# A change to a kernel

A Trainium2 kernel in Tile. Each change is traced through the code before it is run; then its result is given, and at the end why.

## The inputs

From the reference program:

~~~python
D_MODEL = 1024
BATCH = 1
SEQ = 512
DEPTH = 2
N_EVEN = (DEPTH + 1) // 2
N_ODD = DEPTH // 2
CHUNK = 64
EPS = 1e-6
RET_HEADS = 4
RET_DV = D_MODEL // 2 // RET_HEADS
RET_DK = RET_DV
ROPE_BASE = 10000.0
GLA_HEADS = 4
GLA_DV = D_MODEL // 2 // GLA_HEADS
GLA_DK = GLA_DV // 2
GLA_RANK = 16
GLA_TAU = 16.0
AB_SIZES = (RET_HEADS * RET_DK, RET_HEADS * RET_DK, RET_HEADS * RET_DV, RET_HEADS * RET_DV,
            GLA_HEADS * GLA_DK, GLA_HEADS * GLA_DK, GLA_HEADS * GLA_DV, GLA_HEADS * GLA_DV,
            GLA_RANK)
AB_IN = sum(AB_SIZES)
HGRN_DK = 128
HGRN_HEADS = D_MODEL // HGRN_DK
HGRN_DV = D_MODEL // HGRN_HEADS
C_IN = 4 * D_MODEL
D_FF = ((8 * D_MODEL // 3 + 255) // 256) * 256
N_EXPERTS = 8
TOP_K = 2
EXPERT_FF = 7 * D_MODEL // 2
OUT_SCALE = (2 * DEPTH) ** -0.5
DEPTH_2 = 1
N_HEADS_A = 8
HEAD_DIM_A = 64
ROPE_DIM_A = HEAD_DIM_A // 4
NOPE_DIM_A = HEAD_DIM_A - ROPE_DIM_A
KV_RANK = 128
IDX_HEADS = 8
IDX_DIM = 32
IDX_ROPE_DIM = IDX_DIM // 4
def setup_inputs(seed=0):
    out = dict(first_inputs(seed))
    for name, value in second_inputs(seed + 1).items():
        if name != "x":
            out[name + "_2"] = value
    return out
def setup_inputs(seed=0):
    import zlib
    import numpy as np
    out = dict(_drawn_inputs(seed))
    spreads = {}
    factors = {'gla_b_a2': 3.263,
     'ret_norm_g': 5.399,
     'gla_norm_g': 6.493,
     'hgrn_lb_logits': 6.296,
     'hgrn_norm_g': 4.775,
     'g_mix_2': 3.223,
     'g_kv_2': 7.817,
     'g_out_a_2': 8.0,
     'g_out_b_2': 8.0,
     'g_ffn_2': 5.864}
    for name, (base, spread) in spreads.items():
        noise = np.random.default_rng([zlib.crc32(name.encode()), seed]).standard_normal(out[name].shape)
        drawn = base * np.exp(spread * noise) if base else spread * noise
        out[name] = jnp.asarray(drawn.astype(out[name].dtype))
    for name, factor in factors.items():
        out[name] = (out[name] * factor).astype(out[name].dtype)
    return out
~~~

## The kernel

This version passes the check below. Parts that the changes do not touch are left out, as marked.

~~~python
import math
from contextlib import ExitStack, nullcontext
from itertools import chain
from types import SimpleNamespace
import numpy as np
import concourse.bass as bass
import concourse.tile as tile
from concourse import mybir
F = mybir.dt.float32
FR = mybir.dt.float32r
BF = mybir.dt.bfloat16
U8 = mybir.dt.uint8
U32 = mybir.dt.uint32
I32 = mybir.dt.int32
OP = mybir.AluOpType
AF = mybir.ActivationFunctionType
AX = mybir.AxisListType
PSUM = bass.MemoryType.PSUM
DRAM = bass.MemoryType.DRAM
S = 512
D = 1024
NT = 4
ND = 8
NE = 8
CAP = 152
OVR = 384
# ... lines 27 to 42 left out
def _constants():
# ... lines 44 to 47 left out
    for l in range(7):
        h = 1 << l
        mid = (p // (2 * h)) * 2 * h + h
        right = p >= mid
# ... lines 52 to 57 left out
    for l in range(7):
        h = 1 << l
        same = (p[:, None] // (2 * h)) == (p[None, :] // (2 * h))
        later = (p // h) % 2 == 1
        masks.append(np.tile((same & ~later[:, None])[:, later], (1, NT)))
    c["lmask"] = np.concatenate(masks, 1).astype(np.float32)
    dec = np.zeros((128, 4, 4, 128), np.float64)
    for h in range(4):
        lg = math.log1p(-(2.0 ** (-5.0 - h)))
# ... lines 67 to 77 left out
    first = [0] + list(range(16, 40, 8)) + list(range(40, 56, 4)) + list(range(56, 64))
# ... lines 79 to 82 left out
    c["iota_cap"] = np.tile(np.arange(CAP, dtype=np.float32), (128, 1))
    c["iota8"] = np.tile(np.arange(8, dtype=np.float32), (128, 1))
    c["lowtri"] = np.concatenate([(p[:, None] < p[None, :]).astype(np.float32), np.ones((128, 128), np.float32)], 1)
    return c
class K:
    def __init__(self, tc, ctx, a):
        self.tc, self.nc, self.ctx, self.a = tc, tc.nc, ctx, a
        self.consts = ctx.enter_context(tc.tile_pool(name="consts", bufs=1, reuse_waits="tile"))
        self.wraw = ctx.enter_context(tc.tile_pool(name="wraw", bufs=3, reuse_waits="tile"))
        self.wsp = ctx.enter_context(tc.tile_pool(name="wsp", bufs=2, reuse_waits="tile"))
        self.small = ctx.enter_context(tc.tile_pool(name="small", bufs=2, reuse_waits="tile"))
        self.resid = ctx.enter_context(tc.tile_pool(name="resid", bufs=1, reuse_waits="tile"))
        self._c = {}
        self.ident = self.const("ident", [128, 128])
    def const(self, name, shape=None, dt=F, src=None, bufs_pool=None):
        if name in self._c:
            return self._c[name]
        src = self.a[name] if src is None else src
        t = (bufs_pool or self.consts).tile(list(shape or src.shape), dt, name="c_" + name)
        self.nc.sync.dma_start(t, src)
# ... lines 103 to 115 stand in the diff
        return pool.tile([128, 2048], FR, name="wh"), pool.tile([128, 2048], low, name="wl")
    def raw_tile(self):
        self.nraw += 1
        return self.raws[self.nraw % len(self.raws)].tile([128, 2048], F, name="wraw")
    def bcast(self, pool, ap1d, n, name, bufs=None):
# ... lines 121 to 123 left out
    def wload(self, ap, n):
        nc = self.nc
        raw = self.raw_tile()
        nc.sync.dma_start(raw[:, :n] if len(ap.shape) == 2 else raw[:, :n].rearrange("p (a b) -> p a b", a=ap.shape[1]), ap)
        wh, wl = self.wsp_tiles(FR)
# ... lines 129 to 131 left out
    def mm3(self, out, ah, al, bh, bl, start, stop):
        mm = self.nc.tensor.matmul
        mm(out, ah, bh, start=start, stop=False)
        mm(out, ah, bl, start=False, stop=False)
        mm(out, al, bh, start=False, stop=stop)
# ... lines 137 to 153 left out
    def new_ss(self, parts, name="ssq"):
        self.ss = self.small.tile([128, NT, parts], F, name=name)
# ... lines 156 to 159 left out
    def sum_ss(self, ss):
        tot = self.small.tile([128, NT], F, name="rmss")
        self.nc.vector.tensor_reduce(tot, ss, axis=AX.X, op=OP.add)
        return tot
    def rstd(self, tot):
        ms = self.small.tile([128, NT], F, name="rmms")
        self.nc.vector.tensor_scalar(ms, tot, 1.0 / D, EPS, op0=OP.mult, op1=OP.add)
        return self.rsqrt(ms, NT)
# ... lines 168 to 173 left out
        ps = psum.tile([128, S], F, name="tr", bufs=2)
# ... lines 175 to 178 left out
    def to_fm(self, psum, src, nd, xh, xl, g=None):
        nc = self.nc
        for d in range(nd):
            ps = psum.tile([128, S], F, name="tr", bufs=2)
            for t in range(NT):
                nc.tensor.transpose(ps[:, t * 128:(t + 1) * 128], src[:, t, d * 128:(d + 1) * 128], self.ident)
            if g is None:
                nc.scalar.activation(xh[:, d], ps, AF.Copy)
                nc.vector.tensor_sub(xl[:, d], ps, xh[:, d].bitcast(F))
            else:
                nc.scalar.activation(xh[:, d], ps, AF.Copy, scale=g[:, d:d + 1])
                nc.vector.scalar_tensor_tensor(xl[:, d], ps, g[:, d:d + 1], xh[:, d].bitcast(F),
                                               op0=OP.mult, op1=OP.subtract)
# ... lines 192 to 199 left out
    def fm_steps(self, w, psum, xh, xl, evac, nd=ND, cols=256, n=S, tag="mm", bufs=4):
        wh, wl = (t[:, :nd * cols].rearrange("p (d c) -> p d c", d=nd) for t in w)
# ... lines 202 to 209 left out
    def lin_fm(self, psum, ap, xh, xl, evac, nd=ND, cols=256, n=S):
        for _ in self.fm_steps(self.wload(ap, nd * cols), psum, xh, xl, evac, nd, cols, n):
            pass
    def tm_steps(self, w, psum, xh, xl, evac, nd=ND, cols=256, tag="mm", bufs=4):
        wh, wl = (t[:, :nd * cols].rearrange("p (d c) -> p d c", d=nd) for t in w)
# ... lines 215 to 224 left out
    def lin_tm(self, psum, ap, xh, xl, evac, nd=ND, cols=256):
        for _ in self.tm_steps(self.wload(ap, nd * cols), psum, xh, xl, evac, nd, cols):
            pass
    def fill_steps(self, jobs, psum, xh, xl, then=None, bufs=2):
        aps = [j[1] for j in jobs if not callable(j)] + [then]
        at = 0
# ... lines 231 to 247 left out
            ps = psum.tile([128, 4, 128], F, name="mm", bufs=4)
# ... lines 249 to 253 left out
            ps = psum.tile([128, 4, 128], F, name="mm", bufs=4)
# ... lines 255 to 261 left out
    def gated_tile(self, work, psum, kq, exps, heads, v, o_out, nxt, fill, pace):
# ... lines 263 to 268 left out
        ps = psum.tile([128, NT, nh], F, name="mm", bufs=4)
# ... lines 270 to 272 left out
        for hi in range(nh):
            acc = work.tile([128, 4, 128], F, name=f"acc{hi}", bufs=1)
# ... lines 275 to 277 left out
            far.append(work.tile([128, 6, 128], F, name=f"far{hi}", bufs=1))
# ... lines 279 to 307 left out
                ps = psum.tile([128, nh, 4, 64], F, name="mm", bufs=4)
# ... lines 309 to 321 left out
                ps = psum.tile([128, nh, 2, 128], F, name="mm", bufs=4)
# ... lines 323 to 330 left out
                    ps = psum.tile([128, nh, 2, 128], F, name="mm", bufs=4)
# ... lines 332 to 336 left out
        for hi, (p0, p1, vc) in enumerate(heads):
            ps = psum.tile([128, 4, 128], F, name="mm", bufs=4)
            acc, fr = accs[hi], far[hi]
# ... lines 340 to 349 left out
    def head_norm(self, o, ss, gate, nh, name):
# ... lines 351 to 355 left out
        for h in range(nh):
            for t in range(NT):
                c = slice(h * 128, (h + 1) * 128)
                nc.vector.scalar_tensor_tensor(gate[:, t, c], o[:, t, c], r[:, h * NT + t:h * NT + t + 1],
                                               gate[:, t, c], op0=OP.mult, op1=OP.mult)
    def evac_o(self, work, ps, o, ss, h):
        nc = self.nc
        c = slice(h * 128, (h + 1) * 128)
        nc.scalar.activation(o[:, :, c], ps, AF.Copy)
# ... lines 365 to 371 stand in the diff
            cs = slice(c * 256, (c + 1) * 256)
            hv = h[:, 2 * tp:2 * tp + 2, cs]
            nc.vector.tensor_tensor(hv, ps, hv, op=OP.add)
            for t in (2 * tp, 2 * tp + 1):
# ... lines 376 to 381 stand in the diff
        c2 = float(np.uint32(np.float32(2 * math.pi - c1).view(np.uint32) & np.uint32(0xFFFFF000)).view(np.float32))
        c3 = 2 * math.pi - c1 - c2
        for r, off in ((cos, 0.25), (sin, 0.0)):
            n = work.tile(shape, F, name=name + "n")
# ... lines 386 to 388 left out
            nc.vector.scalar_tensor_tensor(r, n, -c2, r, op0=OP.mult, op1=OP.add)
# ... lines 390 to 394 left out
    def mixer_ab(self, h):
        tc, nc, a = self.tc, self.nc, self.a
        with ExitStack() as c:
            ph = c.enter_context(tc.tile_pool(name="ab", bufs=1, reuse_waits="tile"))
            psum = c.enter_context(tc.tile_pool(name="abp", bufs=1, space=PSUM, reuse_waits="tile"))
            self.open_w()
            xh = ph.tile([128, ND, S], FR, name="xh")
            xl = ph.tile([128, ND, S], FR, name="xl")
# ... lines 403 to 422 left out
    def gla(self, c, psum, xh, xl, y):
        tc, nc, a = self.tc, self.nc, self.a
        with tc.tile_pool(name="gla", bufs=1, reuse_waits="tile") as ph, tc.tile_pool(name="glaw", bufs=2, reuse_waits="tile") as work:
# ... lines 426 to 441 left out
                ps = psum.tile([128, 2, 256], F, name="mm", bufs=4)
# ... lines 443 to 462 left out
            ss = ph.tile([128, 16], F, name="ss")
# ... lines 464 to 477 left out
    def retention(self, c, psum, xh, xl, y):
# ... lines 479 to 481 left out
        with tc.tile_pool(name="ret", bufs=1, reuse_waits="tile") as ph, tc.tile_pool(name="retw", bufs=2, reuse_waits="tile") as work:
# ... lines 483 to 494 left out
            def rot(ps, which, head):
                raw = work.tile([128, S], F, name="rraw", bufs=2)
# ... lines 497 to 514 left out
            ss = ph.tile([128, 16], F, name="ss")
# ... lines 516 to 521 left out
                    ps = psum.tile([128, S], F, name="mm", bufs=4)
# ... lines 523 to 525 left out
                ps = psum.tile([128, 4, 128], F, name="mm", bufs=4)
# ... lines 527 to 532 left out
    def ffn(self, h):
        tc, nc, a = self.tc, self.nc, self.a
        NF = 22
        with ExitStack() as c:
            ph = c.enter_context(tc.tile_pool(name="ffn", bufs=1, reuse_waits="tile"))
            psum = c.enter_context(tc.tile_pool(name="ffnp", bufs=1, space=PSUM, reuse_waits="tile"))
            self.open_w()
            xh = ph.tile([128, ND, S], FR, name="xh")
            xl = ph.tile([128, ND, S], FR, name="xl")
            self.normed_fm(psum, h, self.const("norm_ffn_0"), xh, xl)
            work = c.enter_context(tc.tile_pool(name="ffnw", bufs=2, reuse_waits="tile"))
# ... lines 544 to 559 left out
            for half in range(2):
                ps = [psum.tile([128, S], F, name="mm", bufs=4) for _ in range(NT)]
                for gi in range(6):
                    nf = min(4, NF - 4 * gi)
                    wh, wl = self.wload(a["ffn_w_down"][half, gi][:, :nf * 512], nf * 512)
                    for t in range(NT):
                        for f in range(nf):
                            ft = 4 * gi + f
                            ts = slice(t * 128, (t + 1) * 128)
                            ws = slice(f * 512, (f + 1) * 512)
# ... lines 570 to 574 left out
    def mixer_c(self, h):
        tc, nc, a = self.tc, self.nc, self.a
        with ExitStack() as c:
            ph = c.enter_context(tc.tile_pool(name="hg", bufs=1, reuse_waits="tile"))
            psum = c.enter_context(tc.tile_pool(name="hgp", bufs=1, space=PSUM, reuse_waits="tile"))
            self.open_w()
            xh = ph.tile([128, ND, S], FR, name="xh")
            xl = ph.tile([128, ND, S], FR, name="xl")
# ... lines 583 to 585 left out
            lg = self.const("hgrn_lb", [128, 2, 8])
# ... lines 587 to 596 left out
            nc.vector.tensor_tensor(e[:, 1], e[:, 1], r, op=OP.mult)
            nc.vector.tensor_add(lb, e[:, 0], e[:, 1])
            nc.vector.tensor_sub(lb, lb, e[:, 0])
            om = ph.tile([128, 8], F, name="om")
            nc.vector.tensor_scalar(om, lb, -1.0, 1.0, op0=OP.mult, op1=OP.add)
# ... lines 602 to 608 stand in the diff
                    p.kq = [work.tile([128, 2, S], F, name="kq", bufs=4) for _ in range(2)]
                    p.lfh = work.tile([128, NT, 256], FR, name="lfh")
                    p.lfl = work.tile([128, NT, 256], FR, name="lfl")
                    p.v = work.tile([128, NT, 256], F, name="v")
                    lff = p.v.rearrange("p (f a) c -> p f (a c)", f=2)
# ... lines 614 to 633 left out
                        ps = psum.tile([128, S], F, name="tr", bufs=2)
# ... lines 635 to 654 left out
            for pr, p in enumerate(pairs):
# ... lines 656 to 658 left out
                todo = self.fill_steps(todo, psum, xh, xl, w[6 + pr] if pr < 2 else w[15] if pr == 2 else None)
                o = work.tile([128, NT, 256], F, name="o", bufs=1)
                ss = work.tile([128, 8], F, name="ss")
                for f in range(2):
                    exps = self.gated_tile(work, psum, p.kq[f], exps, [(0, 128, slice(f * 128, f * 128 + 128))], p.v,
                                           lambda hi, ps: self.evac_o(work, ps, o, ss, f),
                                           lambda hd=2 * pr + f + 1: exps_of(hd), todo, PACE if pr < 3 else 1)
                for _ in todo:
                    pass
                self.head_norm(o, ss, y[:, :, 256 * pr:256 * pr + 256], 2, "nc")
# ... lines 669 to 676 stand in the diff
        NF = 28
        with ExitStack() as c:
# ... lines 679 to 685 stand in the diff
            yo = dram.tile([NE * OVR, D], F, name="yo")
            g = self.const("norm_ffn_1")
            gates = ph.tile([128, 2, NT], F, name="gates")
            pos = ph.tile([128, 2, NT], I32, name="pos")
# ... lines 690 to 701 stand in the diff
                ld = [nc.scalar.dma_start(xr, xg[e * C:e * C + 128]),
                      nc.scalar.dma_start(xr2, xg[e * C + 128:(e + 1) * C])]
                for l in ld:
# ... lines 705 to 731 stand in the diff
                hb = [work.tile([128, 7, C], BF, name=f"hb{i}", bufs=1) for i in range(4)]
                for ch in range(NF // 2):
                    sums = []
                    for name in ("moe_w_gate", "moe_w_up"):
                        wh, wl = ready.pop(0) if ready else self.wload_b(a[name][e, ch], 2048)
                        wh = wh.rearrange("p (d c) -> p d c", d=ND)
                        wl = wl.rearrange("p (d c) -> p d c", d=ND)
                        t = work.tile([128, 2, C], F, name=name[-4:])
                        for f in range(2):
                            ps = psum.tile([128, 2, C], F, name="mm", bufs=4)
# ... lines 742 to 759 left out
                last = e == NE - 1
                if not last:
                    nxt = prep(e + 1)
# ... lines 763 to 767 left out
                if not last:
                    yr = work.tile([128, D], F, name="yr", bufs=1)
                yr2 = work.tile([C2, D], F, name="yr2", bufs=1)
                for d in range(ND):
                    ps = psum.tile([128, 2, C], F, name="mm", bufs=4)
                    for half in range(2):
                        wh, wl = self.wload_b(a["moe_w_down"][e, d, half], 1792)
# ... lines 775 to 778 left out
                        for f in range(14):
                            ft = 14 * half + f
                            fs = slice(f * 128, (f + 1) * 128)
                            nc.tensor.matmul(ps[:, 0], wl[:, fs], hb[ft // 7][:, ft % 7], start=False,
                                             stop=ft == NF - 1)
                    t = work.tile([128, C], F, name="yt")
                    nc.scalar.activation(t, ps[:, 1], AF.Copy)
                    nc.vector.tensor_add(t, ps[:, 0], t)
                    pt = psum.tile([128, 2, 128], F, name="tr", bufs=2)
# ... lines 788 to 794 stand in the diff
                    if last:
                        ps = psum.tile([128, NT, 128], F, name="cb", bufs=2)
                        for t in range(NT):
                            ts = slice(t * 128, (t + 1) * 128)
                            nc.tensor.matmul(ps[:, t], sel[0][:, ts], y1, start=True, stop=False)
                            nc.tensor.matmul(ps[:, t], sel[1][:, ts], y2, start=False, stop=True)
                        hv = h[:, :, ds]
                        nc.vector.tensor_tensor(hv, ps, hv, op=OP.add)
                        for t in range(NT):
                            self.square(ss[0], t, d, h[:, t, ds])
                        nc.vector.tensor_tensor(hv, hv, gf[:, None, ds].to_broadcast([128, NT, 128]), op=OP.mult)
                        for t in range(NT):
                            self.square(ss[1], t, d, h[:, t, ds])
                if not last:
# ... lines 809 to 818 stand in the diff
        out = [work.tile([128, S], F, name="xr", bufs=1), work.tile([C2, S], F, name="xr2", bufs=1)]
        for t in range(NT):
            one = [work.tile([128, CAP], F, name="yt") for _ in range(2)]
            for k in range(2):
                nc.vector.tensor_scalar(one[k], it, pf[:, k, t:t + 1], gates[:, k, t:t + 1], op0=OP.is_equal, op1=OP.mult)
            nc.vector.tensor_add(one[0], one[0], one[1])
            pt = psum.tile([128, 2, 128], F, name="tr", bufs=2)
            nc.tensor.transpose(pt[:, 0], one[0][:, :128], self.ident)
            nc.tensor.transpose(pt[:C2, 1], one[0][:, 128:], self.ident)
# ... lines 828 to 831 left out
    def wload_b(self, ap, n):
        nc = self.nc
        raw = self.raw_tile()
        nc.sync.dma_start(raw[:, :n], ap)
        wh, wl = self.wsp_tiles(BF)
        nc.scalar.activation(wh[:, :n], raw[:, :n], AF.Copy)
        nc.vector.tensor_sub(wl[:, :n], raw[:, :n], wh[:, :n].bitcast(F))
        return wh[:, :n], wl[:, :n]
    def scatter_rows(self, dst, pos, xn, rows):
        self.scatters = []
        for k in range(2):
            for t in range(NT):
                s = self.nc.gpsimd.indirect_dma_start(
                    out=dst[:, :], out_offset=bass.IndirectOffsetOnAxis(ap=pos[:, k, t:t + 1], axis=0),
                    in_=xn[t], in_offset=None, bounds_check=rows - 1, oob_is_err=False)
                for p in self.scatters:
                    self.tc.declare_no_dep(s.ins, p.ins, reason="distinct rows")
                self.scatters.append(s)
    def gather_add(self, work, h, src, pos, gates, rows):
        nc = self.nc
        for t in range(NT):
            pair = work.tile([128, 2 * ND * CAP], F, name="xhl")
            for k in range(2):
                yt = pair[:, k * D:(k + 1) * D]
                nc.gpsimd.memset(yt, 0.0)
                nc.gpsimd.indirect_dma_start(
                    out=yt, out_offset=None, in_=src[:, :],
                    in_offset=bass.IndirectOffsetOnAxis(ap=pos[:, k, t:t + 1], axis=0),
# ... lines 860 to 923 stand in the diff
        nc.vector.reciprocal(gates[:, 0], r)
        nc.vector.tensor_tensor(gates[:, 1], e, gates[:, 0], op=OP.mult)
        nc.vector.scalar_tensor_tensor(p, idf, float(OVR), rk, op0=OP.mult, op1=OP.add)
        nc.vector.tensor_scalar(p, p, 1e6 - C, None, op0=OP.add)
        nc.vector.tensor_tensor(opos, p, over, op=OP.subtract)
        fl = pre.tile([1, 3, NE], F, name="fl")
        for q in range(3):
            nc.vector.tensor_scalar(fl[:, q], pr[0:1, NT], float(C + 128 * q), None, op0=OP.is_gt)
        nc.vector.tensor_copy(flags.rearrange("o (e q) -> o q e", q=3), fl)
# ... lines 933 to 939 stand in the diff
            for z in (xo, yo):
                v = z[n * OVR:(n + 1) * OVR].rearrange("(p r) d -> p (r d)", p=128)
                nc.sync.dma_start(v.rearrange("p (a b) -> p a b", b=256), self.zero[:, None, :].to_broadcast([128, 12, 256]))
        xn = []
        for t in range(NT):
            xt = po.tile([128, 7 * 2 * CAP], F, name=f"hid{t}", bufs=1)[:, :D]
            nc.vector.tensor_scalar(xt, h[:, t], rstd[:, t:t + 1], None, op0=OP.mult)
            xn.append(xt)
        main = self.scatters
        self.scatter_rows(xo, opos, xn, NE * OVR)
        sc, self.scatters = self.scatters, main
        tc.strict_bb_all_engine_barrier()
        with tc.For_i(0, NE, 1) as e:
            for q in range(3):
                rv = nc.values_load(flags[0:1, bass.ds(3 * e + q, 1)], min_val=0, max_val=1)
                with tc.If(rv > 0):
                    xr = po.tile([128, 2 * ND * CAP], F, name="xhl")[:, :D]
                    nc.sync.dma_start(xr, xo[bass.ds(e * OVR + 128 * q, 128)])
                    xf = po.tile([128, 7 * 2 * CAP], F, name="hid0", bufs=1)[:, :D].rearrange("p (d c) -> p d c", d=ND)
                    for d in range(ND):
                        ps = psum.tile([128, 128], F, name="tr", bufs=2)
                        nc.tensor.transpose(ps, xr[:, d * 128:(d + 1) * 128], self.ident)
                        nc.scalar.activation(xf[:, d], ps, AF.Copy, scale=g[:, d:d + 1])
                    hid = [po.tile([128, 7 * 2 * CAP], F, name=f"hid{i}", bufs=1)[:, :1792].rearrange(
                        "p (f c) -> p f c", f=14) for i in (1, 2)]
                    for ch in range(14):
                        sums = []
                        for name in ("moe_w_gate", "moe_w_up"):
                            raw = self.wraw.tile([128, 2048], F, name="wraw")
                            nc.sync.dma_start(raw, a[name][bass.ds(e, 1), ch].rearrange("o p c -> (o p) c"))
                            w = raw.rearrange("p (d c) -> p d c", d=ND)
                            ps = psum.tile([128, 2, 128], F, name="mm", bufs=4)
                            for f in range(2):
                                for d in range(ND):
                                    nc.tensor.matmul(ps[:, f], w[:, d, f * 128:(f + 1) * 128], xf[:, d],
                                                     start=d == 0, stop=d == ND - 1)
                            sums.append(ps)
                        hv = hid[ch // 7][:, 2 * (ch % 7):2 * (ch % 7) + 2]
                        nc.scalar.activation(hv, sums[0], AF.Silu)
                        nc.vector.tensor_tensor(hv, sums[1], hv, op=OP.mult)
                    yr = po.tile([128, 2 * ND * CAP], F, name="xhl")[:, :D]
                    for d in range(ND):
                        ps = psum.tile([128, 128], F, name="mm", bufs=4)
                        for half in range(2):
                            raw = self.wraw.tile([128, 2048], F, name="wraw")
                            nc.sync.dma_start(raw[:, :1792],
                                              a["moe_w_down"][bass.ds(e, 1), d, half].rearrange("o p c -> (o p) c"))
                            for f in range(14):
                                ft = 14 * half + f
                                nc.tensor.matmul(ps, hid[half][:, f], raw[:, f * 128:(f + 1) * 128], start=ft == 0,
                                                 stop=ft == 27)
                        nc.scalar.activation(yr[:, d * 128:(d + 1) * 128], ps, AF.Copy)
                    nc.sync.dma_start(yo[bass.ds(e * OVR + 128 * q, 128)], yr)
        self.gather_add(po, h, yo, opos, gates, NE * OVR)
    def ada_begin(self, pool):
        nc, a = self.nc, self.a
        self.ada_c = self.bcast(pool, a["c_2"], D, "adac")
        nc.scalar.activation(self.ada_c, self.ada_c, AF.Silu)
        self.ada_pool = pool
        self.mod = self.consts.tile([128, 48], F, name="mod")
        self.ada_b = self.const("b_ada_2", [128, 48], bufs_pool=pool)
    def ada_step(self, j):
        nc = self.nc
        raw = self.raw_tile()
        nc.sync.dma_start(raw, self.a["w_ada_2"][j])
# ... lines 1005 to 1010 left out
    def ada_fm(self, psum, h, r, gname, c0, xh, xl, name, tm=None):
# ... lines 1012 to 1016 left out
        with self.tc.tile_pool(name=name + "p", bufs=2, reuse_waits="tile") as pre:
# ... lines 1018 to 1032 left out
            ps = psum.tile([128, S], F, name="tr", bufs=2)
# ... lines 1034 to 1052 left out
    def attend(self, work, psum, units, step):
        nc = self.nc
        def logits(x):
# ... lines 1056 to 1058 left out
            ps = psum.tile([128, S], F, name="mm", bufs=MMB)
# ... lines 1060 to 1068 left out
        def turn(x):
            pt = psum.tile([128, S], F, name="tr", bufs=2)
            for j in range(x.t + 1):
                nc.tensor.transpose(pt[:, j * 128:(j + 1) * 128], x.p[:, j * 128:(j + 1) * 128], self.ident)
            x.pt = work.tile([128, S], F, name="atq", bufs=3)
# ... lines 1074 to 1097 left out
    def units(self, q, k, kl, bias, mask, v, o, c0):
        for t in range(NT):
            first = None
# ... lines 1101 to 1105 left out
    def mixer2(self, h):
        tc, nc, a = self.tc, self.nc, self.a
        with ExitStack() as c:
            dram = c.enter_context(tc.tile_pool(name="m2d", bufs=1, space=DRAM))
            self.open_w()
            hs = dram.tile([128, NT * D], F, name="hs")
            with ExitStack() as c2:
                psum = c2.enter_context(tc.tile_pool(name="m2p", bufs=1, space=PSUM, reuse_waits="tile"))
                h = self.mixer2_heads(c2, psum, h, hs)
            psum = c.enter_context(tc.tile_pool(name="m2q", bufs=1, space=PSUM, reuse_waits="tile"))
            ph = c.enter_context(tc.tile_pool(name="m2o", bufs=1, reuse_waits="tile"))
# ... lines 1117 to 1149 left out
        ps = psum.tile([128, S], F, name="tr", bufs=2)
# ... lines 1151 to 1153 left out
    def mixer2_heads(self, c, psum, h, hs):
        tc, nc, a = self.tc, self.nc, self.a
        ph = c.enter_context(tc.tile_pool(name="m2h", bufs=1, reuse_waits="tile"))
        xh = ph.tile([128, ND, S], FR, name="xh")
        xl = ph.tile([128, ND, S], FR, name="xl")
# ... lines 1159 to 1161 left out
        nc.vector.tensor_tensor(t2, t2, self.sum_ss(self.ss2[1]), op=OP.mult)
# ... lines 1163 to 1170 left out
        work = c.enter_context(tc.tile_pool(name="m2w", bufs=2, reuse_waits="tile"))
# ... lines 1172 to 1211 left out
        for ch in range(2):
# ... lines 1213 to 1217 left out
        m.fp = c3.enter_context(tc.tile_pool(name="m2f", bufs=1, reuse_waits="tile"))
        with tc.tile_pool(name="m2i", bufs=1, reuse_waits="tile") as idx:
# ... lines 1220 to 1238 left out
        top = self.index_masks(ph, sc, msk)
# ... lines 1240 to 1255 left out
    def latent_units(self, psum, m, upto, top, sm, causal, msk, idr, ca, sa, o):
# ... lines 1257 to 1259 left out
        with tc.tile_pool(name="m2l", bufs=1, reuse_waits="tile") as ld:
# ... lines 1261 to 1281 left out
                ps = psum.tile([128, S], F, name="mm", bufs=MMB)
# ... lines 1283 to 1297 left out
                    ps = psum.tile([128, S], F, name="mm", bufs=MMB)
# ... lines 1299 to 1302 left out
                ps = psum.tile([128, S], F, name="mm", bufs=MMB)
# ... lines 1304 to 1332 left out
            ps = psum.tile([128, S], F, name="tr", bufs=2)
# ... lines 1334 to 1343 left out
                ps = psum.tile([128, S], F, name="mm", bufs=MMB)
# ... lines 1345 to 1371 left out
        nc.scalar.activation(fe, fe, AF.Exp, scale=-1.0)
# ... lines 1373 to 1376 left out
        cu = psum.tile([8, S], F, name="mm", bufs=MMB)
# ... lines 1378 to 1384 left out
        nc.scalar.activation(c1, cu, AF.Copy, scale=-8.0)
# ... lines 1386 to 1405 left out
    def moe_zero(self, c):
        self.xgdram = c.enter_context(self.tc.tile_pool(name="xgdram", bufs=1, space=DRAM))
        self.xg = self.xgdram.tile([NE * CAP, D], F, name="xg")
    def moe_zero_step(self, n):
        rows = self.xg[n * 2 * CAP:(n + 1) * 2 * CAP].rearrange("(p r) d -> p (r d)", p=CAP // 2)
# ... lines 1411 to 1417 left out
        before, cur = self.wave[t], []
# ... lines 1419 to 1458 left out
                ps = psum.tile([128, 2, 2, 128], F, name="ps", bufs=2)
# ... lines 1460 to 1479 left out
        at = 0
# ... lines 1481 to 1517 left out
        fl = sel.tile([128, 2, 4, 16], F, name="pfl")
# ... lines 1519 to 1531 left out
        nc.vector.tensor_reduce(sm, gw, axis=AX.X, op=OP.add)
# ... lines 1533 to 1540 left out
    def peer(self, h):
        tc, nc, a = self.tc, self.nc, self.a
        NC = 64
        GB = 5
        NR = NRES
        NH = 5
        pool = lambda c, *x, **y: c.enter_context(tc.tile_pool(*x, reuse_waits="tile", **y))
        with ExitStack() as c:
            dram = c.enter_context(tc.tile_pool(name="ped", bufs=1, space=DRAM))
# ... lines 1550 to 1590 left out
            with ExitStack() as c2:
                ph = pool(c2, name="pe", bufs=1)
                psum = c2.enter_context(tc.tile_pool(name="pep", bufs=1, space=PSUM, reuse_waits="tile"))
                work = pool(c2, name="pew", bufs=2)
                xh = ph.tile([128, ND, S], FR, name="xh")
                xl = ph.tile([128, ND, S], FR, name="xl")
# ... lines 1597 to 1659 left out
            with tc.tile_pool(name="pvg", bufs=1, space=PSUM, reuse_waits="tile") as pg:
                g2 = self.row_bcast(pg, ph, self.mod[:, 40:48], "g2")
            psum = c.enter_context(tc.tile_pool(name="pvp", bufs=1, space=PSUM, reuse_waits="tile"))
# ... lines 1663 to 1674 left out
                    at = work.tile([128, 2, GT], F, name="at", bufs=2)
# ... lines 1676 to 1718 left out
        raw = self.wraw.tile([128, 2048], F, name="wraw")
# ... lines 1720 to 1723 left out
        raw = self.wraw.tile([128, 2048], F, name="wraw")
# ... lines 1725 to 1731 left out
        ss = k.new_ss(1)
# ... lines 1733 to 1761 left out
    parts = np.split(w, np.cumsum([512, 512, 512, 512, 256, 256, 512, 512])[:8], axis=1)
# ... lines 1763 to 1833 left out
~~~

## The check

Each version is built for the chip and then run in the instruction-level simulator with its race detector on. The run must end, and the outputs must be finite and agree with the reference within bounds. A version can fail by a data race, a semaphore race, a deadlock, NaN or inf, wrong values, a read of memory that it has not written, or a refusal by the build. The simulator fills memory that was never written with NaN and refuses most reads of bytes that still belong to an earlier tile. Tile gives a tile its slot at its first write; tiles of one tag take their slots in the order in which the code first writes them, while other ready work may be reordered; a deadlock over slots is found when the kernel is built.

## Change 1, to the kernel above

~~~diff
--- before.py
+++ after.py
@@ -103,13 +103,14 @@
         if bufs_pool is None:
             self._c[name] = t
         return t
-    def open_w(self, c=None, more=0):
+    def open_w(self, more=None):
         self.ahead = None
         self.raws, self.wsps = [self.wraw] * 3, [self.wsp] * 2
         self.nraw = self.nwsp = 0
         if more:
-            self.raws += [c.enter_context(self.tc.tile_pool(name="wraw2", bufs=more, reuse_waits="tile"))] * more
-            self.wsps += [c.enter_context(self.tc.tile_pool(name="wsp2", bufs=more, reuse_waits="tile"))] * more
+            self.raws += [more[0]] * 2
+            self.wsps += [more[1]] * 2
+            self.nraw, self.nwsp = 4, 3
     def wsp_tiles(self, low):
         self.nwsp += 1
         pool = self.wsps[self.nwsp % len(self.wsps)]
@@ -365,7 +366,7 @@
         for t in range(NT):
             junk = self.small.tile([128, D], BF, name="diag", bufs=1)[:, :128]
             nc.scalar.activation(junk, ps[:, t], AF.Square, accum_out=ss[:, h * NT + t:h * NT + t + 1])
-    def out_proj(self, psum, ap, nchunk, xh, xl, h):
+    def out_proj(self, psum, ap, nchunk, xh, xl, h, after=None):
         nc = self.nc
         ss = self.new_ss(nchunk)
         def evac(tp, ps, c):
@@ -376,6 +377,10 @@
                 self.square(ss, t, c, h[:, t, cs])
         for c in range(nchunk):
             self.lin_tm(psum, ap[c], xh, xl, lambda tp, ps, c=c: evac(tp, ps, c))
+            if after is not None and c:
+                after(c - 1)
+        if after is not None:
+            after(nchunk - 1)
     def sincos(self, work, ang, cos, sin, shape, name):
         nc = self.nc
         c1 = 6.28125
@@ -602,7 +607,8 @@
             tiny = ph.tile([128, 1], F, name="tiny")
             nc.vector.memset(tiny, 1e-19)
             self.normed_fm(psum, h, self.const("norm_mix_1"), xh, xl)
-            work = c.enter_context(tc.tile_pool(name="hgw", bufs=2, reuse_waits="tile"))
+            c2 = ExitStack()
+            work = c2.enter_context(tc.tile_pool(name="hgw", bufs=2, reuse_waits="tile"))
             w = a["c_w_in"]
             def project(pr, p):
                 def begin():
@@ -669,8 +675,46 @@
                 self.moe_zero_step(pr)
                 for n in range(8 * pr, 8 * pr + 8):
                     self.peer_zero_step(n)
+            c2.close()
+            logits = self.moe_begin(psum, h)
             self.to_fm(psum, y, ND, xh, xl)
-            self.out_proj(psum, a["c_w_out"], 4, xh, xl, h)
+            self.out_proj(psum, a["c_w_out"], 4, xh, xl, h, logits)
+    def moe_begin(self, psum, h):
+        tc, nc, a = self.tc, self.nc, self.a
+        self.mc = ExitStack()
+        self.mw = [self.mc.enter_context(tc.tile_pool(name=n, bufs=2, reuse_waits="tile", side="right"))
+                   for n in ("wraw2", "wsp2")]
+        self.iota_cap = self.mc.enter_context(tc.tile_pool(name="moei", bufs=1, side="right")).tile(
+            [128, CAP], F, name="iotac")
+        nc.sync.dma_start(self.iota_cap, a["iota_cap"])
+        self.mr = ExitStack()
+        rp = self.mr.enter_context(tc.tile_pool(name="moeb", bufs=1, reuse_waits="tile", side="right"))
+        g = self.const("norm_ffn_1")
+        wr = rp.tile([128, 64], F, name="wr")
+        nc.sync.dma_start(wr, a["moe_router"])
+        low = rp.tile([128, 256], F, name="lowf")
+        nc.sync.dma_start(low, a["lowtri"])
+        self.low = rp.tile([128, 256], BF, name="low")
+        nc.vector.tensor_copy(self.low, low)
+        self.iota8 = self.const("iota8", [128, 8])
+        self.lg = rp.tile([8, S], F, name="lg")
+        acc = psum.tile([8, S], F, name="fl", bufs=2)
+        def after(c):
+            for d in (2 * c, 2 * c + 1):
+                ps = psum.tile([128, S], F, name="tr", bufs=2)
+                for t in range(NT):
+                    nc.tensor.transpose(ps[:, t * 128:(t + 1) * 128], h[:, t, d * 128:(d + 1) * 128], self.ident)
+                x = rp.tile([128, S], F, name="rx", bufs=2)
+                nc.scalar.activation(x, ps, AF.Copy, scale=g[:, d:d + 1])
+                nc.tensor.matmul(acc, wr[:, d * 8:(d + 1) * 8], x, start=d == 0, stop=d == ND - 1)
+            if c == 1:
+                usual = self.raws, self.wsps
+                self.raws, self.wsps = self.mw[:1], self.mw[1:]
+                self.ready = [self.wload_b(a[n][0, 0], 2048) for n in ("moe_w_gate", "moe_w_up")]
+                self.raws, self.wsps = usual
+            if c == 3:
+                nc.scalar.activation(self.lg, acc, AF.Copy)
+        return after
     def moe(self, h):
         tc, nc, a = self.tc, self.nc, self.a
         C, C2 = CAP, CAP - 128
@@ -679,7 +723,6 @@
             ph = c.enter_context(tc.tile_pool(name="moe", bufs=1, reuse_waits="tile"))
             dram = c.enter_context(tc.tile_pool(name="moed", bufs=1, space=DRAM))
             psum = c.enter_context(tc.tile_pool(name="moep", bufs=1, space=PSUM, reuse_waits="tile"))
-            self.mo = ph
             xg = self.xg
             yg = dram.tile([(NE - 1) * C, D], F, name="yg")
             xo = dram.tile([NE * OVR, D], F, name="xo")
@@ -690,12 +733,27 @@
             opos = ph.tile([128, 2, NT], I32, name="opos")
             flags = ph.tile([1, NE * 3], I32, name="flags")
             anyo = ph.tile([1, 1], I32, name="anyo")
-            self.open_w(c, 2)
+            self.open_w(self.mw)
             rstd = ph.tile([128, NT], F, name="mrstd")
-            with tc.tile_pool(name="moer", bufs=1, reuse_waits="tile") as pre:
-                xn, done = self.moe_route(pre, psum, h, g, gates, pos, opos, flags, anyo, rstd)
-                self.scatter_rows(xg, pos, xn, NE * C)
+            ranks = self.moe_ranks(ph, psum)
+            self.mr.close()
             work = c.enter_context(tc.tile_pool(name="moew", bufs=2, reuse_waits="tile"))
+            done, first = self.moe_route(ph, work, h, ranks, gates, pos, opos, flags, anyo, rstd)
+            def parts():
+                return work.tile([128, ND, 2, C], FR, name="xhl"), work.tile([128, ND, C], BF, name="xb")
+            def split(d, ps, xhl, xb):
+                nc.scalar.activation(xhl[:, d, 0], ps, AF.Copy, scale=g[:, d:d + 1])
+                nc.scalar.activation(xb[:, d], ps, AF.Copy, scale=g[:, d:d + 1])
+                nc.vector.scalar_tensor_tensor(xhl[:, d, 1], ps, g[:, d:d + 1], xhl[:, d, 0].bitcast(F),
+                                               op0=OP.mult, op1=OP.subtract)
+            def prep_first():
+                x = parts()
+                for d in range(ND):
+                    ps = psum.tile([128, C], F, name="tr", bufs=2)
+                    for t in range(NT):
+                        nc.tensor.matmul(ps, h[:, t, d * 128:(d + 1) * 128], first[:, t], start=t == 0, stop=t == NT - 1)
+                    split(d, ps, *x)
+                return x
             def prep(e):
                 xr = work.tile([128, D], F, name="xr", bufs=1)
                 xr2 = work.tile([C2, D], F, name="xr2", bufs=1)
@@ -705,27 +763,23 @@
                     for s in self.scatters:
                         tc.add_manual_dep(l.ins, s.ins.name, mybir.DependencyInfo(
                             mybir.DependencyClass.Sync, mybir.DependencyReason.DATA), reason="rows scattered")
-                xhl = work.tile([128, ND, 2, C], FR, name="xhl")
-                xb = work.tile([128, ND, C], BF, name="xb")
+                x = parts()
                 for d in range(ND):
                     ps = psum.tile([128, C], F, name="tr", bufs=2)
                     nc.tensor.transpose(ps[:, :128], xr[:, d * 128:(d + 1) * 128], self.ident)
                     nc.tensor.transpose(ps[:, 128:], xr2[:, d * 128:(d + 1) * 128], self.ident[:C2, :C2])
-                    nc.scalar.activation(xhl[:, d, 0], ps, AF.Copy, scale=g[:, d:d + 1])
-                    nc.scalar.activation(xb[:, d], ps, AF.Copy, scale=g[:, d:d + 1])
-                    nc.vector.scalar_tensor_tensor(xhl[:, d, 1], ps, g[:, d:d + 1], xhl[:, d, 0].bitcast(F),
-                                                   op0=OP.mult, op1=OP.subtract)
-                return xhl, xb
+                    split(d, ps, *x)
+                return x
             order = ExitStack()
             for x in done:
                 order.enter_context(tc.issue_after(x.ins))
-            ready = [self.wload_b(a[n][0, ch], 2048) for ch in range(2) for n in ("moe_w_gate", "moe_w_up")]
-            rv = nc.values_load(anyo[0:1, 0:1], min_val=0, max_val=1)
-            with tc.If(rv > 0):
-                self.moe_overflow(work, psum, h, g, rstd, gates, opos, flags, xo, yo)
-            nxt = prep(0)
+            ready = self.ready + [self.wload_b(a[n][0, 1], 2048) for n in ("moe_w_gate", "moe_w_up")]
+            nxt = prep_first()
             for e in range(NE):
                 if e == 1:
+                    rv = nc.values_load(anyo[0:1, 0:1], min_val=0, max_val=1)
+                    with tc.If(rv > 0):
+                        self.moe_overflow(work, psum, h, g, rstd, gates, opos, flags, xo, yo)
                     order.close()
                 xhl, xb = nxt
                 hid = [work.tile([128, 7, 2, C], FR, name=f"hid{i}", bufs=1) for i in range(4)]
@@ -788,7 +842,7 @@
                     nc.tensor.transpose(pt[:, 0], t[:, :128], self.ident)
                     nc.tensor.transpose(pt[:C2, 1], t[:, 128:], self.ident)
                     ds = slice(d * 128, (d + 1) * 128)
-                    y1 = work.tile([128, 128], F, name="y1") if last else yr[:, ds]
+                    y1 = work.tile([128, 2, C], F, name="w_up")[:, 0, :128] if last else yr[:, ds]
                     y2 = yr2[:, ds]
                     nc.scalar.activation(y1, pt[:, 0], AF.Copy)
                     nc.scalar.activation(y2, pt[:C2, 1], AF.Copy)
@@ -809,10 +863,11 @@
                     nc.scalar.dma_start(yg[e * C:e * C + 128], yr)
                     nc.scalar.dma_start(yg[e * C + 128:(e + 1) * C], yr2)
             self.ss2 = ss
+        self.mc.close()
     def moe_select(self, work, psum, pos, gates, row0):
         nc = self.nc
         C2 = CAP - 128
-        it = self.const("iota_cap", [128, CAP], bufs_pool=self.mo)
+        it = self.iota_cap
         pf = self.small.tile([128, 2, NT], F, name="selp", bufs=1)
         nc.vector.tensor_copy(pf, pos)
         nc.vector.tensor_scalar(pf, pf, float(-row0), None, op0=OP.add)
@@ -860,64 +915,60 @@
                     bounds_check=rows - 1, oob_is_err=False)
                 nc.gpsimd.tensor_mul(yt, yt, gates[:, k, t:t + 1].to_broadcast([128, D]))
                 nc.gpsimd.tensor_add(h[:, t], h[:, t], yt)
-    def moe_route(self, pre, psum, h, g, gates, pos, opos, flags, anyo, rstd):
-        tc, nc, a = self.tc, self.nc, self.a
-        C = CAP
-        xh = pre.tile([128, ND, S], FR, name="xh")
-        xl = pre.tile([128, ND, S], FR, name="xl")
-        low = self.const("lowtri", [128, 256], bufs_pool=pre)
-        self.to_fm(psum, h, ND, xh, xl, g)
-        nc.vector.tensor_copy(rstd, self.rstd(self.sum_ss(self.ss)))
-        xn = pre.tile([128, NT, D], F, name="moxn")
-        raw = self.wraw.tile([128, 2048], F, name="wraw")
-        nc.sync.dma_start(raw[:, :64], a["moe_router"])
-        wh = pre.tile([128, 64], FR, name="rwh")
-        wl = pre.tile([128, 64], FR, name="rwl")
-        nc.scalar.activation(wh, raw[:, :64], AF.Copy)
-        nc.vector.tensor_sub(wl, raw[:, :64], wh.bitcast(F))
-        ps = psum.tile([128, S], F, name="mm", bufs=4)
-        for d in range(ND):
-            ws = slice(d * 8, (d + 1) * 8)
-            self.mm3(ps[:8], wh[:, ws], wl[:, ws], xh[:, d], xl[:, d], d == 0, d == ND - 1)
-        lg = pre.tile([8, S], F, name="lg")
-        done = [nc.scalar.activation(lg, ps[:8], AF.Copy)]
+    def moe_ranks(self, pre, psum):
+        nc = self.nc
         pt = psum.tile([128, NT, 8], F, name="tr", bufs=2)
         for t in range(NT):
-            nc.tensor.transpose(pt[:, t], lg[:, t * 128:(t + 1) * 128], self.ident[:8, :8])
-        lt = pre.tile([128, NT, 8], F, name="lt")
-        nc.vector.tensor_tensor(lt, pt, rstd[:, :, None].to_broadcast([128, NT, 8]), op=OP.mult)
-        for t in range(NT):
-            nc.vector.tensor_scalar(xn[:, t], h[:, t], rstd[:, t:t + 1], None, op0=OP.mult)
+            nc.tensor.transpose(pt[:, t], self.lg[:, t * 128:(t + 1) * 128], self.ident[:8, :8])
         top = pre.tile([128, NT, 8], F, name="top")
         idx = pre.tile([128, NT, 8], U32, name="idx")
         for t in range(NT):
-            nc.vector.max(top[:, t], lt[:, t])
-            nc.vector.max_index(idx[:, t], top[:, t], lt[:, t])
-        kx = self.const("iota8", [128, 8])
+            nc.vector.max(top[:, t], pt[:, t])
+            nc.vector.max_index(idx[:, t], top[:, t], pt[:, t])
         idf = pre.tile([128, 2, NT], F, name="idf")
         nc.vector.tensor_copy(idf, idx[:, :, 0:2].rearrange("p t k -> p k t"))
         ohs = [128, 2, NT, 8]
         oh = pre.tile(ohs, F, name="oh")
-        nc.vector.tensor_tensor(oh, kx[:, None, None, :].to_broadcast(ohs), idf[:, :, :, None].to_broadcast(ohs),
+        nc.vector.tensor_tensor(oh, self.iota8[:, None, None, :].to_broadcast(ohs), idf[:, :, :, None].to_broadcast(ohs),
                                 op=OP.is_equal)
-        both = pre.tile([128, NT, 8], F, name="both")
+        both = pre.tile([128, NT, 8], BF, name="both")
         nc.vector.tensor_add(both, oh[:, 0], oh[:, 1])
         pr = psum.tile([128, NT + 1, 8], F, name="mm", bufs=4)
         for t in range(NT + 1):
             for u in range(min(t, NT - 1) + 1):
-                nc.tensor.matmul(pr[:, t], low[:, 0:128] if u == t else low[:, 128:256], both[:, u],
+                nc.tensor.matmul(pr[:, t], self.low[:, 0:128] if u == t else self.low[:, 128:256], both[:, u],
                                  start=u == 0, stop=u == min(t, NT - 1))
+        return top, idf, oh, both, pr
+    def moe_route(self, pre, work, h, ranks, gates, pos, opos, flags, anyo, rstd):
+        tc, nc, a = self.tc, self.nc, self.a
+        C = CAP
+        top, idf, oh, both, pr = ranks
+        nc.vector.tensor_copy(rstd, self.rstd(self.sum_ss(self.ss)))
+        b0 = pre.tile([128, NT], F, name="b0")
+        nc.vector.tensor_tensor(b0, both[:, :, 0], rstd, op=OP.mult)
+        r0 = pre.tile([128, NT], F, name="r0")
+        nc.vector.tensor_copy(r0, pr[:, :NT, 0])
+        first = work.tile([128, 7 * 2 * C], F, name="hid2", bufs=1)[:, :NT * C].rearrange("p (t c) -> p t c", t=NT)
+        done = [nc.vector.tensor_scalar(first[:, t], self.iota_cap, r0[:, t:t + 1], b0[:, t:t + 1], op0=OP.is_equal,
+                                        op1=OP.mult) for t in range(NT)]
         rk = pre.tile([128, 2, NT], F, name="rk")
-        t8 = pre.tile(ohs, F, name="t8")
-        nc.vector.tensor_tensor(t8, oh, pr[:, None, :NT].to_broadcast(ohs), op=OP.mult)
-        nc.vector.tensor_reduce(rk, t8, axis=AX.X, op=OP.add)
+        nc.vector.tensor_tensor(oh, oh, pr[:, None, :NT].to_broadcast([128, 2, NT, 8]), op=OP.mult)
+        nc.vector.tensor_reduce(rk, oh, axis=AX.X, op=OP.add)
         over = pre.tile([128, 2, NT], F, name="over")
         nc.vector.tensor_scalar(over, rk, float(C), 1e6, op0=OP.is_ge, op1=OP.mult)
         p = pre.tile([128, 2, NT], F, name="p")
         nc.vector.scalar_tensor_tensor(p, idf, float(C), rk, op0=OP.mult, op1=OP.add)
-        done.append(nc.vector.tensor_tensor(pos, p, over, op=OP.add))
+        nc.vector.tensor_tensor(pos, p, over, op=OP.add)
+        xn = []
+        for t in range(NT):
+            if t % 2 == 0:
+                xp = work.tile([128, 2 * ND * C], F, name="xhl") if t == 0 else work.tile([128, 7 * 2 * C], F, name="hid3", bufs=1)
+            xn.append(xp[:, (t % 2) * D:(t % 2 + 1) * D])
+            nc.vector.tensor_scalar(xn[t], h[:, t], rstd[:, t:t + 1], None, op0=OP.mult)
+        self.scatter_rows(self.xg, pos, xn, NE * C)
         e = pre.tile([128, NT], F, name="e")
         nc.vector.tensor_tensor(e, top[:, :, 1], top[:, :, 0], op=OP.subtract)
+        nc.vector.tensor_tensor(e, e, rstd, op=OP.mult)
         nc.scalar.activation(e, e, AF.Exp)
         r = pre.tile([128, NT], F, name="r")
         nc.vector.tensor_scalar(r, e, 1.0, None, op0=OP.add)
@@ -933,7 +984,7 @@
         m8 = pre.tile([1, 8], F, name="m8")
         nc.vector.max(m8, fl[:, 0])
         nc.vector.tensor_copy(anyo, m8[:, 0:1])
-        return [xn[:, t] for t in range(NT)], done
+        return done, first
     def moe_overflow(self, po, psum, h, g, rstd, gates, opos, flags, xo, yo):
         tc, nc, a = self.tc, self.nc, self.a
         for n in range(NE):
~~~

### Trace

1. Hunks in order.
 - `open_w(more)`: pools `wraw2`/`wsp2` now come from outside; counters start at 4 and 3.
 - `out_proj`: gets an `after` callback per chunk.
 - `mixer_c`: pool `hgw` moves to `c2`, closed before `to_fm`; `moe_begin` is called.
 - `moe_begin`: right-side pools `wraw2`, `wsp2`, `moei`, `moeb`; PSUM tag `fl`; router logits accumulate per chunk; two weight tiles are prefetched.
 - `moe`: `moe_ranks`, `prep_first`, and the overflow `If` moved to e == 1.
 - `y1` takes tag `w_up`; `moe_select` reads `self.iota_cap`.
 - `moe_route` is split: `first` in `hid2`, `xn` in `xhl` and `hid3`.

2. Rotation of weight pools. During the prefetch `self.raws` has one entry, so any `nraw` gives index 0: `wraw2`, two loads, two slots. `wsp2` likewise fills two slots of `wh`/`wl`. In `moe`, `raws` has 5 entries and `nraw = 4`, so the next load is 5 % 5 = 0, `wraw`. `wsps` has 4 and `nwsp = 3`, so the next are 0 and 1, `wsp`. Those are the loads for ch 1. At ch 2 of expert 0, indices 2 and 3 return to `wsp2`, whose pairs were popped at ch 0 and read by earlier matmuls. No slot waits on a later reader.

3. Callback indices. `after(c - 1)` follows `lin_tm` of c, so after(0) runs behind chunk 1, and after(3) at the end. `after(c)` transposes h columns for d = 2c, 2c+1, i.e. c*256 to c*256+255, exactly what `evac` of chunk c wrote through `hv`. The read of h follows that write in the traced program, so Tile orders it. c = 0 gives d = 0, 1; c = 3 gives 6, 7; `stop` falls at d = 7 and `lg` is copied afterwards.

4. Does the open accumulation in `acc` lose its written-bits? The Trainium skill's PSUM page says a `first_mm` matmul clears bits over its whole bank and written quadrants. `acc` is [8, 512] fp32, a full bank, and `tr` and `mm` tiles have their own slots, so no other start lands there. Banks: mm 4, tr 2, fl 2 make 8, provided `fl` is the filling tag; its other users are left out. `fill_steps(..., bufs=2)` beside mm 4 and tr 2 leaves just that room.

5. Pool lifetimes. `c2.close()` removes `hgw` from the left stack after the pair loop; `y`, `xh`, `xl` are needed later, and the printed ones live in `ph`. `moeb` is the last right-side pool and closes first, after `moe_ranks` has traced its readers; `mc` closes after the moe `with`. The order on the right is last in, first out. Tiles needed in `moe` (`lg`, `low`, `iotac`, `ready`) lie in right pools that outlive `mixer_c`.

6. Space. `wraw2` is 16 KiB, and `wsp2` 2 × (8 + 4) KiB, as in the former moe. `ph` gains about 1 KiB of small routing tiles, while `iota_cap` (608 bytes) moves to `moei` and tag `y1` (2 × 512 bytes) disappears. The total cannot be formed from the printed lines; growth is near zero in `moe`, and in `mixer_c` `hgw` is gone before the roughly 48 KiB are taken.

7. Routing values. Logits now lack rstd, a positive factor per token, so top-8 order is unchanged; `e` is multiplied by rstd before Exp, which restores the softmax difference. `max` and `max_index` read `pt` in PSUM, with `top` in SBUF: one PSUM tensor. `both` in BF holds 0 or 1 and `low` 0 or 1, so bf16 products are exact and counts up to 512 sum in fp32. `tensor_add` into BF is elementwise, not a reduction.

8. Expert 0 without a gather. `first[:, t]` is (iota == r0) * b0 with b0 = both[:, :, 0] * rstd. A token with rank 0 to 151 meets one column; rank 152 or more meets none and goes to overflow. The matmul contracts 128 tokens of h[:, t, d] with `first[:, t]` over four t, giving [128, 152] of h * rstd; unused columns are zero. `split` then scales by g as the old path did. Shapes: NT*C = 608 of 2128 columns of `hid2`; D*2 = 2048 fits `xhl` (2432) and `hid3` (2128).

9. Slots in order. `xhl` has two: xn pair 0, then `prep_first`, then `prep(1)`, which takes the first slot after the scatters read it. `hid2` (`first`) is read only by `prep_first`, before the hidden values of expert 0 are written; `hid3` waits for its scatters, which depend on nothing later. No cycle appears.

10. Overflow at e == 1: does it deadlock on `xhl`, since `nxt` of expert 1 is alive through it? One slot holds `nxt`; expert 0's is finished. Inside the body `xr` is last read by the transposes into `xf`, and `yr` is first written after them, so one free slot serves both when slots come from the free pool. `gather_add` takes `pair` four times, one after another, each released by its last `tensor_add`. `hid0` to `hid3` of expert 0 are consumed and expert 1's are not yet written. `wraw` tiles are released once split.

11. Does overflow at that point disturb h? `xt` is made from h before `gather_add` changes it; `prep_first` reads h earlier in the trace; experts 1 to 7 read `xg`, filled by scatters of earlier `xn`. The final `hv` addition comes at e == 7. `prep(1)` carries manual dependencies on `self.scatters`, set in `moe_route` and restored after overflow.

12. `issue_after(done)`: all four are VectorE instructions whose inputs come from ranks and rstd, traced before the block. Nothing they need is inside the block, so the edges do not close a loop. ScalarE and PE lose the former ScalarE edge, which was ordering only; data dependencies remain tracked.

13. `y1` under `w_up`: two buffers of 1216 bytes, 512 bytes used; the last gate/up products are read before the down loop, so turns alternate as the old tag did. `y1` is written by ScalarE, then read by the combine matmuls.

14. Weighing. No certain fault was found. The riskiest new access is the reuse of `xhl` within the overflow block while expert 1's operands are held; it closes with `xr`'s last read in the transpose loop before `yr`'s first write. Residual doubt lies in slot handling around the conditional and in unseen space totals. The forecast is that the version passes.

Verdict before the run: it passes the check (chance of passing: 76 in 100).

### Result

The version deadlocked.

~~~text
DeadlockException: Deadlock detected!
Tile xr_16874 (needed by I-16876, InstDMACopy from kernel.py::760) is waiting for a slot of tag 'xr' (without tag= or offset=, a tile's tag is its name) of pool 'moew' (bufs=1); all of that tag's slots are held by xr_14820.
Tile xr2_16875 (needed by I-16877, InstDMACopy from kernel.py::761) is waiting for a slot of tag 'xr2' (without tag= or offset=, a tile's tag is its name) of pool 'moew' (bufs=1); all of that tag's slots are held by xr2_14821.
Tile xhl_10769 (needed by I-10692, BassTileConditionalBlock from kernel.py::781) is waiting for a slot of tag 'xhl' (without tag= or offset=, a tile's tag is its name) of pool 'moew' (bufs=2); only 1 of that tag's slots is held (by xhl_10008), but this control-flow block can't start until as many are free as its body uses.
Tile wraw_13788 (needed by I-13789, InstDMACopy from kernel.py::890) is waiting for a slot of tag 'wraw' (without tag= or offset=, a tile's tag is its name) of pool 'wraw2' (bufs=2); all of that tag's slots are held by wraw_13494, wraw_13742.
If the tiles on a line above must be live at the same time, raise bufs= for their tag or give some of them another tag.
  line 1881, in kernel: with tile.TileContext(nc, schedule_with_timeline_sim=True) as tc:
~~~

## Trying a fix

The third line is the root: `xhl_10769` belongs to the conditional block at line 781. Tag `xhl` of `moew` has two slots, `xhl_10008` holds one, and the block starts only when as many are free as its body uses, so the body needs both. The change moved `tc.If` from before `prep(0)` to `e == 1`, after `prep(1)` has written the operands that expert 1 reads behind the block. The body takes `xhl` for `xr`, `yr` and the four `pair` tiles. The lines for `xr`, `xr2` and `wraw2` likely name work queued behind it. Moving the block does not help: `first`, `xhl` or `hid` is live at every earlier place. The body must leave `xhl` alone. At `e == 1` expert 0's `hid0` to `hid3` are finished, and 2128 columns hold 2048. Other callers of `gather_add` keep `xhl`.

~~~diff
--- before.py
+++ after.py
@@ -903,8 +903,11 @@
                     self.tc.declare_no_dep(s.ins, p.ins, reason="distinct rows")
                 self.scatters.append(s)
-    def gather_add(self, work, h, src, pos, gates, rows):
+    def gather_add(self, work, h, src, pos, gates, rows, hid=False):
         nc = self.nc
         for t in range(NT):
-            pair = work.tile([128, 2 * ND * CAP], F, name="xhl")
+            if hid:
+                pair = work.tile([128, 7 * 2 * CAP], F, name=f"hid{t}", bufs=1)
+            else:
+                pair = work.tile([128, 2 * ND * CAP], F, name="xhl")
             for k in range(2):
                 yt = pair[:, k * D:(k + 1) * D]
@@ -1005,5 +1008,6 @@
                 rv = nc.values_load(flags[0:1, bass.ds(3 * e + q, 1)], min_val=0, max_val=1)
                 with tc.If(rv > 0):
-                    xr = po.tile([128, 2 * ND * CAP], F, name="xhl")[:, :D]
+                    xy = po.tile([128, 7 * 2 * CAP], F, name="hid3", bufs=1)
+                    xr = xy[:, :D]
                     nc.sync.dma_start(xr, xo[bass.ds(e * OVR + 128 * q, 128)])
                     xf = po.tile([128, 7 * 2 * CAP], F, name="hid0", bufs=1)[:, :D].rearrange("p (d c) -> p d c", d=ND)
@@ -1029,5 +1033,5 @@
                         nc.scalar.activation(hv, sums[0], AF.Silu)
                         nc.vector.tensor_tensor(hv, sums[1], hv, op=OP.mult)
-                    yr = po.tile([128, 2 * ND * CAP], F, name="xhl")[:, :D]
+                    yr = xy[:, D:2 * D]
                     for d in range(ND):
                         ps = psum.tile([128, 128], F, name="mm", bufs=4)
@@ -1042,5 +1046,5 @@
                         nc.scalar.activation(yr[:, d * 128:(d + 1) * 128], ps, AF.Copy)
                     nc.sync.dma_start(yo[bass.ds(e * OVR + 128 * q, 128)], yr)
-        self.gather_add(po, h, yo, opos, gates, NE * OVR)
+        self.gather_add(po, h, yo, opos, gates, NE * OVR, True)
     def ada_begin(self, pool):
         nc, a = self.nc, self.a
~~~

The body then asks for no `xhl` slot, so expert 1's operands can stay live through it. `hid0` to `hid3` were already taken by `xt`, and their holders from expert 0 end with its down products, before the block. `xy` holds both halves in 2048 of 2128 columns, so no space is added. What remains is the risk of another resource held across the moved block, or a race that the deadlock hid; passing is the likelier outcome. Chance of passing: 77 in 100.

The patched version passed the check.

The run confirms that no slot deadlock is left. The patch cures the fault for the check; it was not run on a chip. Whether the overflow body ran is not shown. "The third line" is the message's third `Tile` line, its fourth in all. That `first`, `xhl` or `hid` is live "at every earlier place", and that `gather_add` has other callers, rests on left-out lines. The joined tile `xy` ties the next `xr` load to the last `yr` store.

## Why change 1 failed

A conditional block is scheduled as one unit: by the message, this one can't start until as many slots of tag `xhl` are free as its body uses. A tile written before the block, not used in it and read behind it therefore cannot share a tag whose full `bufs` the body uses. Before the change the `If` stood ahead of `nxt = prep(0)`, so no expert's `xhl` tile was live across it.

On a chip. The build stops while the instructions are being ordered, so no program exists and nothing reaches a chip.

The trace in hindsight. Step 10 went wrong. It asked the right question, "does it deadlock on `xhl`", and saw that "One slot holds `nxt`". It closed with "one free slot serves both when slots come from the free pool", assuming that tiles inside the `If` take slots one by one as outside it. Step 14 named this very place as riskiest and closed it by the same assumption.

Step 9's "No cycle appears" was too wide: it followed `xhl` only through `prep(1)` and left the conditional out. Step 10's account of `hid0` to `hid3` at `e == 1` held, and the patched version rests on it. The space sum of step 6 did not matter to the result. Step 12 was wrong in a side remark that PE loses an edge: `issue_after` binds only the engine of its instruction, so the old edge to a ScalarE instruction held back ScalarE alone.

To carry over. When a conditional block is moved to a point where a tile made before it and not used in it is read after it, count that tile's tag inside the block as a whole: the block starts only when as many of that tag's slots are free as its body uses for tiles made inside it.
